# A change to a kernel

A Trainium2 kernel in Tile. Each change is traced through the code before it is run; then its result is given, and at the end why.

## The inputs

From the reference program:

~~~python
D_MODEL = 1024
BATCH = 1
SEQ = 2048
DEPTH = 1
PLE_DIM = 256
EPS = 1e-6
GM_WIDTH = 512
GM_GROUPS = 8
GM_CHUNK = 128
HG_HEADS = 4
HG_KEY = 128
HG_VAL = 128
HG_CHUNK = 64
HG_KW = HG_HEADS * HG_KEY
HG_VW = HG_HEADS * HG_VAL
IN_SPLITS = [GM_WIDTH, GM_WIDTH, HG_KW, HG_KW, HG_VW, HG_VW, D_MODEL, D_MODEL]
IN_COLS = sum(IN_SPLITS)
N_GROUPS = 4
EXP_PER_GROUP = 8
N_EXPERTS = N_GROUPS * EXP_PER_GROUP
TOP_K = 2
D_EXPERT = 512
MOE_BLOCK = 128
kernel_name = "hybrid_gmlp_hgrn2_hmoe_block"
_drawn_inputs = setup_inputs
def setup_inputs(seed: int = 0) -> dict:
    key = jax.random.key(seed)
    ks = jax.random.split(key, 24)
    def nrm(k, shape, scale):
        return jax.random.normal(k, shape, jnp.float32) * scale
    def gain(k, shape):
        return 1.0 + 0.05 * jax.random.normal(k, shape, jnp.float32)
    L = DEPTH
    return {
        "x": nrm(ks[0], (BATCH, SEQ, D_MODEL), 1.0),
        "p": nrm(ks[1], (DEPTH, BATCH, SEQ, PLE_DIM), 1.0),
        "g_mix": gain(ks[2], (L, D_MODEL)),
        "w_in": nrm(ks[3], (L, D_MODEL, IN_COLS), D_MODEL ** -0.5),
        "gm_ln_g": gain(ks[4], (L, GM_WIDTH)),
        "gm_ln_b": nrm(ks[5], (L, GM_WIDTH), 0.02),
        "gm_w_sp": nrm(ks[6], (L, GM_GROUPS, GM_CHUNK, GM_CHUNK), 0.1 * GM_CHUNK ** -0.5),
        "gm_b_sp": gain(ks[7], (L, GM_GROUPS, GM_CHUNK)),
        "w_up_a": nrm(ks[8], (L, GM_WIDTH, D_MODEL), GM_WIDTH ** -0.5),
        "hg_lb_param": gain(ks[9], (L + 1, HG_KW)),
        "hg_norm_g": gain(ks[10], (L, HG_VW)),
        "w_up_b": nrm(ks[11], (L, HG_VW, D_MODEL), HG_VW ** -0.5),
        "w_out": nrm(ks[12], (L, D_MODEL, D_MODEL), D_MODEL ** -0.5),
        "g_ffn": gain(ks[13], (L, D_MODEL)),
        "w_grp": nrm(ks[14], (L, D_MODEL, N_GROUPS), D_MODEL ** -0.5),
        "w_exp": nrm(ks[15], (L, D_MODEL, N_EXPERTS), D_MODEL ** -0.5),
        "w1": nrm(ks[16], (L, N_EXPERTS, D_MODEL, D_EXPERT), D_MODEL ** -0.5),
        "w3": nrm(ks[17], (L, N_EXPERTS, D_MODEL, D_EXPERT), D_MODEL ** -0.5),
        "w2": nrm(ks[18], (L, N_EXPERTS, D_EXPERT, D_MODEL), D_EXPERT ** -0.5),
        "g_ple": gain(ks[19], (L, D_MODEL)),
        "w_pg": nrm(ks[20], (L, D_MODEL, D_MODEL), D_MODEL ** -0.5),
        "w_ple": nrm(ks[21], (L, PLE_DIM, D_MODEL), PLE_DIM ** -0.5),
        "g_final": gain(ks[22], (D_MODEL,)),
    }
def setup_inputs(seed=0):
    import zlib
    import numpy as np
    out = dict(_drawn_inputs(seed))
    spreads = {}
    factors = {'gm_ln_g': 26.176, 'gm_ln_b': 42.9, 'hg_lb_param': 21.832, 'g_ple': 6.708}
    for name, (base, spread) in spreads.items():
        noise = np.random.default_rng([zlib.crc32(name.encode()), seed]).standard_normal(out[name].shape)
        drawn = base * np.exp(spread * noise) if base else spread * noise
        out[name] = __import__('jax').numpy.asarray(drawn.astype(out[name].dtype))
    for name, factor in factors.items():
        out[name] = (out[name] * factor).astype(out[name].dtype)
    return out
~~~

## The kernel

This version passes the check below. Parts that the changes do not touch are left out, as marked.

~~~python
from contextlib import ExitStack
import concourse.bass as bass
import concourse.tile as tile
from concourse import mybir
from concourse._compat import with_exitstack
from concourse.masks import make_identity
F32 = mybir.dt.float32
F32R = mybir.dt.float32r
BF16 = mybir.dt.bfloat16
I32 = mybir.dt.int32
U32 = mybir.dt.uint32
U8 = mybir.dt.uint8
AF = mybir.ActivationFunctionType
OP = mybir.AluOpType
# ... lines 15 to 17 left out
SYNC = mybir.DependencyInfo(mybir.DependencyClass.Sync, mybir.DependencyReason.DATA)
NOSYNC = mybir.DependencyInfo(mybir.DependencyClass.NoSync, mybir.DependencyReason.DATA)
PSUM = bass.MemoryType.PSUM
DRAM = bass.MemoryType.DRAM
T = 2048
D = 1024
KT = D // 128
NT = T // 128
TB = 512
NB = T // TB
MB = TB // 128
GW = 512
HW = 512
NH = 4
PLE = 256
NG = 4
EPG = 8
NE = 32
DE = 512
EPS = 1e-6
BIG = 1e30
GB = 7
RB = 3
# ... lines 41 to 53 stand in the diff
XB = 6
PB = 5
SB = 3
STEPS = "load+30 product+00 add+20 r add+21 r turn+20 product+01 sigmoid-11 squares+20 squares+21 mult-11 r plus-11 r squares-10 squares-11 sigmoid+00 hi+20 hi+21 r r r lo+20 r lo+21 r r mult+00 r plus+00 r store-20"
LAST1 = "product+00 product+01 product+02 sigmoid-11 r r r r r r r r r r r r store-20 mult-11 plus-11 squares-10 squares-11 scale-10 store-10 sigmoid+00 mult+00 plus+00 sigmoid+01 mult+01 plus+01"
LAST2 = "squares-10 gain-10 some-11 part-10 sigmoid-12 mult-12 plus-12 some-12 root-10 ends-10"
PGE = 3
FIRST = "load+00 W3 load+10 load+20 w0 w1 P0 w2 P1 w3 P2 w4 P3 w5 P4 P5 sig P6 add+00 add+01 turn+00 hi+00 lo+00 hi+01 lo+01 P7 w6 w7 product+00 add+10 add+11 turn+10 squares+00 squares+01 squares+10 squares+11 add+20 add+21 both hi+10 lo+10 hi+11 lo+11 product+01 turn+20 sigmoid+00 hi+20 lo+20 hi+21 lo+21 mult+00 plus+00 squares+20 squares+21 load+30 gfin"
POOLG = 3
FILL = "HHHHEFFFFFFFFF"
def bcast_rows(ap, n, parts=128):
    return bass.AP(tensor=ap.tensor, offset=ap.offset, ap=[[0, parts], [1, n]])
def token_rows(vec, tv, pgrp):
    vec.tensor_single_scalar(tv, tv, 1, op=OP.arith_shift_right)
    vec.tensor_scalar(tv, tv, 4.0, pgrp, op0=OP.mult, op1=OP.add)
@with_exitstack
def tile_hybrid_block(ctx: ExitStack, tc: tile.TileContext, a, out):
    nc = tc.nc
    vec, act, pool, pe = nc.vector, nc.scalar, nc.gpsimd, nc.tensor
    x = a["x"][0]
    p_in = a["p"][0, 0]
    w_in = a["w_in"][0]
    out_r = out[0]
    const = ctx.enter_context(tc.tile_pool(name="const", bufs=1))
    dram = ctx.enter_context(tc.tile_pool(name="dram", bufs=1, space=DRAM))
# ... lines 79 to 82 left out
    x1_d = [dram.tile([128, D], F32, name=f"x1_d{m}") for m in range(NT)]
    ps_a = ctx.enter_context(tc.tile_pool(name="ps_a", bufs=4, space=PSUM))
    ps_b = ctx.enter_context(tc.tile_pool(name="ps_b", bufs=4, space=PSUM))
    def mm():
        return ps_a.tile([128, 512], F32, name="pa")
# ... lines 88 to 99 left out
    junk = const.tile([128, 512], BF16, name="junk")
# ... lines 101 to 108 left out
    def rsqrt(y, v, tmp, on_pool=False):
        vec.tensor_scalar(y.bitcast(I32), v.bitcast(I32), -0.5, 1597463007.0, op0=OP.mult, op1=OP.add)
        for _ in range(3):
            if on_pool:
                pool.tensor_tensor(tmp, y, y, op=OP.mult)
                pool.tensor_tensor(tmp, tmp, v, op=OP.mult)
                pool.tensor_scalar(tmp, tmp, -0.5, 1.5, op0=OP.mult, op1=OP.add)
# ... lines 116 to 119 left out
            vec.scalar_tensor_tensor(y, tmp, 1.5, y, op0=OP.add, op1=OP.mult)
    def rms_scale(ss, n, pl, on_pool=False):
# ... lines 122 to 124 left out
        vec.tensor_tensor(tot, ss[:, :, 0], ss[:, :, 1], op=OP.add)
        vec.tensor_scalar(tot, tot, 1.0 / D, EPS, op0=OP.mult, op1=OP.add)
        rsqrt(rs, tot, tmp, on_pool)
        return rs
    with ExitStack() as fin, ExitStack() as route_ctx, ExitStack() as moe_ctx:
        mix_ctx = ExitStack()
        t2 = fin.enter_context(tc.tile_pool(name="t2", bufs=1))
        wple = t2.tile([128, 2, D], F32, name="wple")
        pT = t2.tile([128, 2, TB], F32, name="pT")
        pq = route_ctx.enter_context(tc.tile_pool(name="pq", bufs=1))
        mr = route_ctx.enter_context(tc.tile_pool(name="mr", bufs=1))
        rt = route_ctx.enter_context(tc.tile_pool(name="rt", bufs=1))
        sm = route_ctx.enter_context(tc.tile_pool(name="sm", bufs=2))
        wx = route_ctx.enter_context(tc.tile_pool(name="wx", bufs=8))
        r13 = [fin.enter_context(tc.tile_pool(name="r13a", bufs=4, side="right", reuse_waits="tile"))]
        gran = mix_ctx.enter_context(tc.tile_pool(name="gran", bufs=GB, side="right"))
        wraw = mix_ctx.enter_context(tc.tile_pool(name="wraw", bufs=RB, side="right"))
        mc = mix_ctx.enter_context(tc.tile_pool(name="mc", bufs=1, side="right"))
        wk = mix_ctx.enter_context(tc.tile_pool(name="wk", bufs=UB, side="right"))
        C = {}
        def u(name, dt=F32):
            return wk.tile([128, TB], dt, name=name, tag="u")
        def mcols(name, src, n):
# ... lines 148 to 158 stand in the diff
            if POOLG <= n < POOLG + 3:
                k = min(KT - 1, 2 * (n - POOLG) + 1)
                after(whi, C["h"][k][0])
                after(wlo, C["h"][k][1])
            return hi, lo
        def split(src):
            hi = u("hi", F32R)
            act.activation(hi, src, AF.Copy)
            lo = u("lo", F32R)
            vec.tensor_tensor(lo, src, hi.bitcast(F32), op=OP.subtract)
            return hi, lo
        def fm(w, c0, xs):
            n_k = w.shape[0] // 128
            wv = w.rearrange("(h k p) c -> h p k c", p=128, k=4)
            ps = mm()
            for kh in range(n_k // 4):
                hi, lo = wgran(wv[kh][:, :, c0:c0 + 128], 4, 128)
                for k4 in range(4):
                    k = 4 * kh + k4
                    xhi, xlo = xs[k]
                    pe.matmul(ps, hi[:, k4], xhi, start=k == 0, stop=False)
                    pe.matmul(ps, hi[:, k4], xlo, start=False, stop=False)
                    pe.matmul(ps, lo[:, k4], xhi, start=False, stop=k == n_k - 1)
# ... lines 182 to 203 stand in the diff
            C["hng"] = mcols("hng", a["hg_norm_g"][0], NH)
            lbp = [mcols(f"lbp{i}", a["hg_lb_param"][i], NH) for i in range(2)]
            lbm = mc.tile([128, NH], F32, name="lbm")
            after(vec.tensor_tensor(lbm, lbp[0], lbp[1], op=OP.max), C["h"][-1][1])
            for i in range(2):
                vec.tensor_tensor(lbp[i], lbp[i], lbm, op=OP.subtract)
                act.activation(lbp[i], lbp[i], AF.Exp)
            vec.tensor_tensor(lbm, lbp[0], lbp[1], op=OP.add)
            vec.reciprocal(lbm, lbm)
            C["lb"] = lb = mc.tile([128, NH], F32, name="lb")
            vec.tensor_tensor(lb, lbp[0], lbm, op=OP.mult)
            C["oml"] = oml = mc.tile([128, NH], F32, name="oml")
            vec.tensor_scalar(oml, lb, -1.0, 1.0, op0=OP.mult, op1=OP.add)
            C["moml"] = moml = mc.tile([128, NH], F32, name="moml")
            vec.tensor_scalar(moml, oml, -1.0, None, op0=OP.mult)
            ones = mc.tile([128, 128], F32, name="ones")
            vec.memset(ones, 1.0 / 128.0)
            C["ones"] = mc.tile([128, 128], F32R, name="onesr")
            vec.tensor_copy(C["ones"], ones)
            C["cmask"] = cmask = mc.tile([128, TB], F32, name="cmask")
            vec.memset(cmask, 1.0)
            vec.memset(cmask.rearrange("p (c t) -> p c t", t=64)[:, :, 0:1], 0.0)
# ... lines 226 to 236 left out
            C["S0"] = [[mc.tile([128, 128], F32, name=f"S0_{h}_{i}") for i in range(2)] for h in range(NH)]
            for h in range(NH):
                vec.memset(C["S0"][h][0], 0.0)
        def setup_gmlp():
# ... lines 241 to 261 left out
            for j in range(4):
                for g in range(2):
                    c0 = (2 * j + g) * 64
                    pe.matmul(pt[64 * g:64 * g + 64, j * 128:(j + 1) * 128], lnb[:, c0:c0 + 64],
                              wspT[:, 2 * j + g], start=True, stop=True)
            vec.tensor_tensor(gmB, pt.rearrange("p (j t) -> p j t", j=4), bsp, op=OP.add)
        def setup_route():
            C["gffn"] = gffn = mr.tile([128, D], F32, name="gffn")
            after(nc.sync.dma_start(gffn, bcast_rows(a["g_ffn"][0], D)), C["gran"])
# ... lines 271 to 273 left out
            for w, c0, c1 in ((a["w_grp"][0], 0, NG), (a["w_exp"][0], NG, NG + NE)):
                nc.sync.dma_start(wrf[:, :, c0:c1], w.rearrange("(k p) c -> p k c", p=128))
# ... lines 276 to 286 left out
            C["before"] = before = mr.tile([128, 128], BF16, name="before")
# ... lines 288 to 310 left out
        def load_x(b):
            xs = []
            ss = sm.tile([128, MB, 2], F32, name="ss")
            for m in range(MB):
                r0 = b * TB + m * 128
                hs = []
                for c in range(2):
                    xt = wx.tile([128, TB], F32, name="xt", tag="xt")
                    nc.sync.dma_start(xt, x[r0:r0 + 128, 512 * c:512 * c + 512])
                    act.activation(junk, xt, AF.Square, accum_out=ss[:, m, c:c + 1])
                    hs.append(xt)
                xs.append(hs)
            parts = [((0, 1), rms_scale(ss[:, 0:2], 2, sm)), ((2, 3), rms_scale(ss[:, 2:4], 2, sm))] if b == 0 else \
                [(range(MB), rms_scale(ss, MB, sm))]
            for c in range(2):
                for ms, rs in parts:
                    for m in ms:
                        vec.tensor_scalar(xs[m][c], xs[m][c], rs[:, m - ms[0]:m - ms[0] + 1], None, op0=OP.mult)
            return xs
        def build_h(xs):
            h = []
            for k in range(KT):
                pt = px()
                for m in range(MB):
                    pe.transpose(pt[:, m * 128:(m + 1) * 128], xs[m][k // 4][:, (k % 4) * 128:(k % 4) * 128 + 128],
# ... lines 336 to 338 left out
                hi, lo = t[:, 2 * (k % 2)], t[:, 2 * (k % 2) + 1]
                c0 = act.activation(hi, pt, AF.Copy, scale=gmix[:, k:k + 1])
                c1 = vec.scalar_tensor_tensor(lo, pt, gmix[:, k:k + 1], hi.bitcast(F32), op0=OP.mult, op1=OP.subtract)
                h.append((hi, lo))
                C.setdefault("h", []).append((c0, c1))
            return h
        class Head:
            def __init__(self, b, h, it, h_t):
                self.b, self.h, self.it, self.h_t = b, h, it, h_t
                self.hs = slice(h * 128, (h + 1) * 128)
            def col(self, n):
                return C[n][:, self.h:self.h + 1]
            def forget(self):
                ps = fm(w_in, 1536 + 128 * self.h, self.h_t)
                self.sf = u("sf")
                act.activation(self.sf, ps, AF.Sigmoid)
            def query(self):
                ps = fm(w_in, 1024 + 128 * self.h, self.h_t)
                self.qs = u("qs")
                act.activation(self.qs, ps, AF.Sigmoid)
                vec.tensor_tensor(self.qs, ps, self.qs, op=OP.mult)
            def og(self):
                self.pg = fm(w_in, 2560 + 128 * self.h, self.h_t)
            def og2(self):
                self.so = u("so")
                act.activation(self.so, self.pg, AF.Sigmoid)
            def decay(self):
# ... lines 366 to 368 left out
                vec.tensor_scalar(kk, kk, self.col("moml"), self.col("oml"), op0=OP.mult, op1=OP.add)
                bb = u("bb")
                vec.tensor_tensor_scan(bb, C["cmask"], lf, 0.0, OP.mult, OP.add)
# ... lines 372 to 383 left out
            def att(self):
                pa = px().rearrange("p (m t) -> p m t", m=4)
                for m in range(MB):
                    ms = slice(m * 128, (m + 1) * 128)
                    pe.matmul(pa[:, m, :], self.en[:, ms], self.z[:, ms], start=True, stop=True)
                pk = px()
                for m in range(MB):
                    ms = slice(m * 128, (m + 1) * 128)
                    pe.transpose(pk[:, ms], self.te[:, ms], ident)
                self.kt = u("kt")
                act.activation(self.kt, pk, AF.Copy)
                self.am = C["attm"][self.h % 2]
                vec.copy_predicated(self.am, C["amask"], pa)
            def state(self):
                self.Ss = [C["S0"][self.h][self.b % 2]]
                pd = [px().rearrange("p (m v) -> p m v", m=4) for _ in range(2)]
                for c in range(8):
                    m, r0 = c // 2, (c % 2) * 64
                    pe.matmul(pd[c % 2][:, m], self.kt[r0:r0 + 64, m * 128:(m + 1) * 128],
                              self.it[m][r0:r0 + 64, self.hs], start=True, stop=True)
                sg = [u("sg").rearrange("p (c v) -> p c v", c=4) for _ in range(2)]
                for c in range(8):
                    dst = sg[c // 4][:, c % 4] if c < 7 else C["S0"][self.h][(self.b + 1) % 2]
                    vec.scalar_tensor_tensor(dst, self.Ss[c], self.eb[:, c * 64 + 63:c * 64 + 64], pd[c % 2][:, c // 2],
                                             op0=OP.mult, op1=OP.add)
                    self.Ss.append(dst)
            def read(self):
                self.po = px()
                for m in range(MB):
                    o = self.po[:, m * 128:(m + 1) * 128]
                    pe.matmul(o, self.it[m][:, self.hs], self.am[:, m], start=m == 0, stop=False, skip_group_check=True)
                    for c in range(2):
                        pe.matmul(o[:, 64 * c:64 * c + 64], self.Ss[2 * m + c],
                                  self.z[:, 128 * m + 64 * c:128 * m + 64 * c + 64],
                                  start=False, stop=m == MB - 1 and c == 1, skip_group_check=True)
                self.oq = u("oq")
                act.activation(self.oq, self.po, AF.Square)
                self.sq = split(self.oq)
            def norm(self):
                pm = px()
                for i, part in enumerate(self.sq):
                    pe.matmul(pm, C["ones"], part, start=i == 0, stop=i == 1)
                rr = self.oq
                act.activation(rr, pm, AF.Ln, bias=eps)
                act.activation(rr, rr, AF.Exp, scale=-0.5)
                vec.tensor_tensor(rr, self.po, rr, op=OP.mult)
                vec.scalar_tensor_tensor(rr, rr, self.col("hng"), self.so, op0=OP.mult, op1=OP.mult)
# ... lines 431 to 442 stand in the diff
                t = u("ut")
                act.activation(t, ps, AF.Gelu_apprx_tanh)
                ut.append(t)
                yield
            mv = sm.tile([128, MB, 2], F32, name="mv")
            for m in range(MB):
                st = sm.tile([128, 6], F32, name="st")
                vec.bn_stats(st, vt[m])
                vec.bn_aggr(mv[:, m], st)
            vr = sm.tile([128, MB], F32, name="vr")
            vy = sm.tile([128, MB], F32, name="vy")
            vtmp = sm.tile([128, MB], F32, name="vtmp")
            vec.tensor_scalar(vr, mv[:, :, 1], EPS, None, op0=OP.add)
            rsqrt(vy, vr, vtmp)
            for m in range(MB):
                vec.tensor_scalar(vt[m], vt[m], mv[:, m, 0:1], vy[:, m:m + 1], op0=OP.subtract, op1=OP.mult)
            for j in range(4):
                ps = px()
                for m in range(MB):
                    for g in range(2):
                        c0 = (2 * j + g) * 64
                        pe.matmul(ps[64 * g:64 * g + 64, m * 128:(m + 1) * 128], vt[m][:, c0:c0 + 64],
                                  C["wspT"][:, 2 * j + g], start=True, stop=True)
                t1 = u("t1")
                vec.scalar_tensor_tensor(t1.rearrange("p (m t) -> p m t", t=128),
                                         ps.rearrange("p (m t) -> p m t", t=128), C["lng"][:, j:j + 1],
                                         C["gmB"][:, j:j + 1, :].to_broadcast([128, MB, 128]),
                                         op0=OP.mult, op1=OP.add)
                vec.tensor_tensor(t1, t1, ut[j], op=OP.mult)
                ya.append(split(t1))
            yield
        def gated(w_up, gate0, j, h_t, y):
            ps = fm(w_in, gate0 + 128 * j, h_t)
            s = u("sgate")
            act.activation(s, ps, AF.Sigmoid)
            ps = fm(w_up, 128 * j, y)
            vec.tensor_tensor(s, ps, s, op=OP.mult)
            return s
        scat = []
        def ple_rows(m4, raw):
            nc.sync.dma_start(raw, p_in[m4 * TB:m4 * TB + TB].rearrange("(m p) c -> p m c", p=128))
        def ple_turn(raw, to):
            for k in range(2):
                pp = px()
                for m in range(MB):
                    pe.transpose(pp[:, m * 128:(m + 1) * 128], raw[:, m, k * 128:(k + 1) * 128], ident)
                vec.tensor_copy(to[:, k], pp)
        def ple_tile(m, turned, o, cols=range(2)):
            for c in cols:
                cs = slice(512 * c, 512 * c + 512)
                ps = mm()
                for k in range(2):
                    pe.matmul(ps, turned[:, k, m * 128:(m + 1) * 128], wple[:, k, cs], start=k == 0, stop=k == 1)
                act.activation(o[:, cs], ps, AF.Copy)
        def load_x1(b):
            x1 = []
            for m in range(MB):
                r0 = b * TB + m * 128
                hs = []
                for c in range(2):
                    xr = wx.tile([128, TB], F32, name="x1l", tag="xt") if b + 1 == NB else u("x1")
                    nc.sync.dma_start(xr, x[r0:r0 + 128, 512 * c:512 * c + 512])
                    hs.append(xr)
# ... lines 506 to 522 stand in the diff
                pe.transpose(pt[:, m * 128:(m + 1) * 128], x1[m][k // 4][:, (k % 4) * 128:(k % 4) * 128 + 128], ident)
            g = C["gcol"][:, k:k + 1]
            hi = new("hi", F32R)
            act.activation(hi, pt, AF.Copy, scale=g)
            lo = new("lo", F32R)
            vec.scalar_tensor_tensor(lo, pt, g, hi.bitcast(F32), op0=OP.mult, op1=OP.subtract)
            return hi, lo
        def logits(pl, k, part):
            hi, lo = part
            if k == 0:
                pe.matmul(pl[:100], C["wr"][:, k], hi, start=True, stop=False)
            pe.matmul(pl[:36], C["wr"][:, k, 0:36], lo, start=False, stop=False)
            if k:
                pe.matmul(pl[:100], C["wr"][:, k], hi, start=False, stop=k == KT - 1)
        def router(b, x1, ss, pl, k0, new, new_h):
            pl = pl or mm()
            part = None
            for k in range(k0, KT):
                last, part = part, column(k, x1, new)
                if last:
                    logits(pl, k - 1, last)
                if k == KT - 2:
                    rs = rms_scale(ss, MB, sm)
                if k < KT - 1:
                    yield
            logits(pl, KT - 1, part)
            lt = new("lt")
            act.activation(lt[:100], pl[:100], AF.Copy)
            yield
# ... lines 552 to 554 left out
            yield from route(b, pt, rs)
            for m in range(MB):
                mt = b * MB + m
                hx = new_h()
                for c in range(2):
                    for P in range(2):
                        cs = slice(256 * P, 256 * P + 256)
                        jk = lambda t: t.rearrange("p (j k) -> p j k", k=KT)
                        vec.scalar_tensor_tensor(hx[c][:, cs].rearrange("p (k j) -> p j k", k=KT), jk(x1[m][c][:, cs]),
                                                 rs[:, m:m + 1], jk(C["gffn"][:, 512 * c:512 * c + 512][:, cs]),
                                                 op0=OP.mult, op1=OP.mult)
                    (nc.sync if b + 1 == NB else pool).dma_start(
                        h2_d[mt * 512:(mt + 1) * 512].rearrange("(t P) c -> t P c", P=4)[:, 2 * c:2 * c + 2],
                        hx[c].rearrange("p (P f) -> p P f", P=2))
                yield
        def route(b, pt, rs):
            L = rt.tile([128, MB, 36], F32, name="L")
            act.activation(L, pt[:, :, 0:36], AF.Copy)
            vec.tensor_tensor(L, L, pt[:, :, 64:100], op=OP.add)
# ... lines 574 to 585 left out
            vec.tensor_tensor(ep.rearrange("p m (g e) -> p m g e", g=NG),
                              L[:, :, NG:].rearrange("p m (g e) -> p m g e", g=NG),
                              gq[:, :, :, None].to_broadcast([128, MB, NG, EPG]), op=OP.add)
# ... lines 589 to 600 left out
            vec.tensor_tensor(ab, oh[:, :, 0], oh[:, :, 1], op=OP.add)
            yield
            pr = px().rearrange("p (m c) -> p m c", m=MB)
            for m in range(MB):
                pe.matmul(pr[:, m, 0:NE], C["before"], ab[:, m], start=True, stop=False)
                for mm in range(m):
                    pe.matmul(pr[:, m, 0:NE], C["onesb"], ab[:, mm], start=False, stop=False)
# ... lines 608 to 611 left out
            for j in range(2):
                vec.tensor_reduce(rk[:, :, j], oh[:, :, j], axis=AX.X, op=OP.add)
            ad = rt.tile([128, MB, 2], I32, name="ad")
            vec.scalar_tensor_tensor(ad, rk, float(NE), ef, op0=OP.mult, op1=OP.add)
# ... lines 616 to 623 left out
            for m in range(MB):
                vec.tensor_tensor(C["acc"], C["acc"], ab[:, m], op=OP.add)
# ... lines 626 to 630 left out
            vec.tensor_reduce(pg, ge, axis=AX.X, op=OP.add)
# ... lines 632 to 637 left out
            vec.tensor_scalar(er, ed, 1.0, None, op0=OP.add)
            vec.reciprocal(er, er)
            gs = slice(b * MB, (b + 1) * MB)
# ... lines 641 to 643 left out
            yield
        def u_pair():
            return [u("hx") for _ in range(2)]
# ... lines 647 to 650 left out
        def load_expert(i):
            e = ORDER[i]
            w13, w2 = [], []
            for t in range(4):
                raw = r13[i % 2].tile([128, 2, 2, 512], F32, name="w13r", tag="w13")
                for n in range(2):
                    w = (a["w1"], a["w3"])[n][0, e].rearrange("(p k) c -> p k c", k=KT)
                    ld = nc.sync.dma_start(raw[:, n], w[:, 2 * t:2 * t + 2])
                    if i:
                        behind_rows(ld)
                w13.extend((raw[:, :, 0], raw[:, :, 1]))
                yield
            for k in range(4):
                w2.append(rw.tile([128, D], F32, name="w2r", tag="w2", bufs=W2B))
                ld = nc.sync.dma_start(w2[k], a["w2"][0, e, 128 * k:128 * k + 128])
                if i:
                    behind_rows(ld)
            yield w13, w2
        loading = load_expert(0)
        xs = load_x(0)
        gmix = mcols("gmix", a["g_mix"][0], KT)
        h_t = build_h(xs)
        pend = None
        for b in range(NB):
# ... lines 675 to 685 stand in the diff
            hd = [Head(b, h, it, h_t) for h in range(NH)]
            for step in HGRN.split():
                if step == "G":
                    if b == 0 and "wspT" not in C:
                        setup_gmlp()
                    next(gm, None)
                elif step == "R":
                    next(ro, None)
                else:
                    getattr(hd[int(step[-1])], step[:-1])()
            for _ in ro:
                pass
            for _ in gm:
                pass
            yb = [d.out for d in hd]
            if b == 0:
                setup_route()
            if b + 1 < NB:
                xs = load_x(b + 1)
            else:
                pturn = {1: pT, 2: pq.tile([128, 2, TB], F32, name="pT2"), 3: pT}
                praw = pq.tile([128, MB, PLE], F32, name="praw")
                after(nc.sync.dma_start(wple, a["w_ple"][0].rearrange("(k p) c -> p k c", p=128)), C["gran"])
                for m4 in range(1, 3):
                    ple_rows(m4, praw)
                    ple_turn(praw, pturn[m4])
                ple_rows(3, praw)
            ma = [gated(a["w_up_a"][0], 3072, j, h_t, ya) for j in range(8)]
            x1 = load_x1(b)
            mg = []
            for j in range(8):
                s = gated(a["w_up_b"][0], 4096, j, h_t, yb)
                vec.tensor_tensor(s, ma[j], s, op=OP.add)
                mg.append(split(s))
            if b + 1 < NB:
# ... lines 721 to 731 stand in the diff
                logits(pl, k, part)
            pend = (b, x1, ss, pl, len(parts))
        last = router(*pend, u, lambda: h_pair())
        for _ in range(EARLY):
            next(last)
        pt = px()
        pe.matmul(pt[:, 0:NE], C["onesb"], C["acc"], start=True, stop=True)
        vec.tensor_copy(counts, pt[0:1, 0:NE])
        code = sm.tile([1, 3, NG], F32, name="code")
        for j, top in enumerate((128.0, 160.0, 192.0)):
            bit = C["bits"][:, j]
            vec.scalar_tensor_tensor(bit, pt[0:1, 0:NE], top, bit, op0=OP.is_gt, op1=OP.mult)
            vec.tensor_reduce(code[:, j], bit.rearrange("o (g i) -> o g i", i=EPG), axis=AX.X, op=OP.add)
        vec.tensor_tensor(code[:, 0], code[:, 0], code[:, 1], op=OP.add)
        vec.tensor_tensor(codes, code[:, 0], code[:, 2], op=OP.add)
        mix_ctx.close()
        xe = moe_ctx.enter_context(tc.tile_pool(name="xe", bufs=1, side="right", reuse_waits="tile"))
        rw = moe_ctx.enter_context(tc.tile_pool(name="rw", bufs=1, side="right", reuse_waits="tile"))
        rh_ctx = ExitStack()
        rh = rh_ctx.enter_context(tc.tile_pool(name="rh", bufs=4, side="right", reuse_waits="tile"))
        pgraw = []
        def load_pg(k2, behind=None):
            t = r13[0].tile([128, 2, D], F32, name="pgraw", tag="w13")
            ld = nc.sync.dma_start(t, a["w_pg"][0, 256 * k2:256 * k2 + 256].rearrange("(k p) c -> p k c", p=128))
            if behind:
                after(ld, behind)
            pgraw.extend((t[:, 0], t[:, 1]))
# ... lines 759 to 765 left out
        def gather(g, idx, e=0, step=1):
# ... lines 767 to 772 left out
        def put(y, idx):
            n = D // y.shape[1]
            st = pool.indirect_dma_start(out=y_d.rearrange("r (q c) -> (r q) c", q=n),
                                         out_offset=bass.IndirectOffsetOnAxis(ap=idx, axis=0),
                                         in_=y, in_offset=None, bounds_check=2 * T * n - 1, oob_is_err=False)
            for o in puts:
                tc.declare_no_dep(st.ins, o.ins, reason="rows of other assignments")
            puts.append(st)
        def turn_rows(to, g):
            vec.transpose(to.rearrange("p k (q i) -> p k q i", i=32), g.rearrange("p q (k j) -> p k q j", j=32))
        class Expert:
            def __init__(self, i):
                self.e = ORDER[i]
                self.parts = {}
# ... lines 787 to 798 left out
            def x(self):
                self.xhi = xl.tile([128, KT, 128], F32R, name="xhi", tag="xhi", bufs=2)
                act.activation(self.xhi, self.xr[:, :, 0:128], AF.Copy)
            def y(self):
                self.xlo = xl.tile([128, KT, 128], F32R, name="xlo", tag="xlo", bufs=2)
                vec.tensor_tensor(self.xlo, self.xr[:, :, 0:128], self.xhi.bitcast(F32), op=OP.subtract)
            def raw(self, k):
                return self.w13[k] if k < KT else self.w2[k - KT].rearrange("p (n c) -> p n c", n=2)
            def split(self, name, k):
                return self.kept.get((name, k)) or xe.tile([128, 2, 512], F32R, name=name, tag=name, bufs=SPL)
            def keep(self, ks):
                self.ph = [mm() for _ in range(2)]
                self.kept = {(name, k): self.split(name, k) for k in ks for name in ("ehi", "elo")}
            def hi(self, k):
                t = self.split("ehi", k)
                act.activation(t, self.raw(k), AF.Copy)
                self.parts[k] = t, None
            def lo(self, k):
                hi = self.parts[k][0]
                t = self.split("elo", k)
                vec.tensor_tensor(t, self.raw(k), hi.bitcast(F32), op=OP.subtract)
                self.parts[k] = hi, t
            def P(self, k):
                hi, lo = self.parts.pop(k)
                for w, xp in ((hi, self.xhi), (lo, self.xhi), (hi, self.xlo)):
                    for n in range(2):
                        pe.matmul(self.ph[n], xp[:, k], w[:, n], start=k == 0 and w is hi and xp is self.xhi,
                                  stop=k == KT - 1 and xp is self.xlo)
# ... lines 827 to 834 left out
            def G(self):
                self.ghi = xl.tile([128, 256], F32R, name="ghi", tag="ghi", bufs=1)
                act.activation(self.ghi, self.pt[:, 0:256], AF.Copy)
# ... lines 838 to 840 left out
                act.activation(self.gt, self.pt[:, 256:512], AF.Copy)
            def B(self, k):
                if k == 0:
                    self.py = [px() for _ in range(2)]
                js = slice(128 * (k % 2), 128 * (k % 2) + 128)
                if k < 2:
                    hi, lo = self.parts.pop(KT + k)
                    pairs = [(self.ghi, hi), (self.ghi, lo), (self.glo, hi)]
                else:
                    pairs = [(self.gt, self.raw(KT + k))]
# ... lines 851 to 853 left out
            def Y(self):
                y = xe.tile([128, D], F32, name="y", tag="y", bufs=2)
                for c in range(2):
                    act.activation(y[:, 512 * c:512 * c + 512], self.py[c], AF.Copy)
                put(y, yi[:, self.e:self.e + 1])
            def some(self, s, gaps):
                pa, pt, pz = px(), px(), px()
                for k in range(KT):
                    for q in range(4):
                        pe.matmul(pa[32 * q:32 * q + 32, 0:256], self.xr[:, k, 128 + 32 * s:160 + 32 * s],
                                  self.w13[k][:, :, 128 * q:128 * q + 128], start=k == 0, stop=k == KT - 1,
                                  skip_group_check=True)
# ... lines 866 to 870 left out
                st = xl.tile([128, 128], F32, name="st", tag="sg", bufs=2)
                vec.tensor_copy(st, pt[:, 0:128])
                next(gaps, None)
                for k in range(4):
                    for q in range(4):
                        pe.matmul(pz[32 * q:32 * q + 32, 0:256], st[:, 32 * k:32 * k + 32],
                                  self.w2[k][:, 256 * q:256 * q + 256], start=k == 0, stop=k == 3,
                                  skip_group_check=True)
                yz = xl.tile([128, 256], F32, name="yz", tag="yz", bufs=1)
                act.activation(yz, pz[:, 0:256], AF.Copy)
                put(yz, ym[s][:, self.e:self.e + 1])
            def rest(self):
                e = self.e
                n = nc.values_load(counts[0:1, e:e + 1], min_val=0, max_val=T)
                with tc.For_i(192, n, 128) as r:
# ... lines 886 to 899 left out
                    ph = [mm() for _ in range(2)]
# ... lines 901 to 910 left out
                    py = [px() for _ in range(2)]
# ... lines 912 to 916 left out
                    for c in range(2):
                        act.activation(yr[:, 512 * c:512 * c + 512], py[c], AF.Copy)
                    put(yr, yv)
        def ple():
            for m4 in range(1, NB):
                if m4 == 3:
                    ple_turn(praw, pturn[3])
                for m in range(MB):
# ... lines 925 to 928 left out
                    yield
# ... lines 930 to 947 left out
        for j in range(2):
            vec.tensor_scalar(ym[j], te[:, 4 + j], 4.0, pgrp, op0=OP.mult, op1=OP.add)
        for q in range(4):
            ps = slice(32 * q, 32 * q + 32)
            vec.tensor_copy(yi[ps], te[ps, q])
        for _ in fill:
# ... lines 954 to 956 left out
        r13.append(moe_ctx.enter_context(tc.tile_pool(name="r13b", bufs=4, side="right", reuse_waits="tile")))
        xl = moe_ctx.enter_context(tc.tile_pool(name="xl", bufs=1, reuse_waits="tile"))
# ... lines 959 to 961 left out
        def load(src, top):
            done = len(nc.cur_bb.bb.instructions)
            n = nc.values_load(src, min_val=0, max_val=top)
            loads.extend(nc.cur_bb.bb.instructions[done:])
            return n
        done = len(nc.cur_bb.bb.instructions)
        for k in range(2):
            ex[0].hi(k)
            ex[0].lo(k)
# ... lines 971 to 976 left out
        def do(x, words):
            for word in words.split():
# ... lines 979 to 981 left out
                name = {"h": "hi", "v": "hi", "H": "hi", "l": "lo", "u": "lo", "L": "lo"}.get(name, name)
                getattr(x, name)(*([k] if word[1:] else []))
        def gaps(x, words, label, code, bit):
            for i, some in enumerate(words):
# ... lines 986 to 989 left out
                yield
        with tc.manual_schedule():
            ex[0].keep(())
            do(ex[0], BEGIN)
            for i in range(NE + 1):
# ... lines 995 to 999 left out
                elif now:
                    nc.sync.dma_start(gple, a["g_ple"][0].rearrange("(n p) -> p n", p=128))
                    for k2 in range(PGE):
                        load_pg(k2)
# ... lines 1004 to 1018 left out
                if then:
                    then.keep((2,))
                    begun = dict(then.parts)
                if now:
# ... lines 1023 to 1028 left out
                    if then:
                        then.parts = begun
# ... lines 1031 to 1033 left out
        wg_p = fin.enter_context(tc.tile_pool(name="wg_p", bufs=1, side="right", reuse_waits="tile"))
        fp = fin.enter_context(tc.tile_pool(name="fp", bufs=3, side="right", reuse_waits="tile"))
        fs = fin.enter_context(tc.tile_pool(name="fs", bufs=4, side="right", reuse_waits="tile"))
        gfin = fs.tile([128, D], F32, name="gfin", bufs=1)
        y_v = y_d.rearrange("(m p j) d -> m p j d", p=128, j=2)
        class Tile:
            def __init__(self, mt):
                self.mt = mt
                self.xt = fp.tile([128, D], F32, name="xt", bufs=XB)
                nc.sync.dma_start(self.xt, x1_d[mt])
                self.yt = fp.tile([128, 2, D], F32, name="yt", bufs=2)
                self.load = nc.sync.dma_start(self.yt, y_v[mt])
                if mt >= MB:
                    self.pt = fp.tile([128, D], F32, name="pt", bufs=PB)
                    nc.sync.dma_start(self.pt, ple_d[mt])
                self.ps, self.sg = [], {}
                ends = CUTS if mt + 1 == NT else (0, 512, D)
                self.cs = [slice(*e) for e in zip(ends, ends[1:])]
                self.ws = [e.stop - e.start for e in self.cs]
            def add(self, j):
                vec.scalar_tensor_tensor(self.xt, self.yt[:, j], gate[:, self.mt, j:j + 1], self.xt,
                                         op0=OP.mult, op1=OP.add)
            def squares(self, c):
                if c == 0:
                    self.ss = fs.tile([128, 4], F32, name="ss", bufs=6)
                act.activation(junk, self.xt[:, 512 * c:512 * c + 512], AF.Square, accum_out=self.ss[:, c:c + 1])
            def some(self, c):
                act.activation(junk[:, 0:self.ws[c]], self.xt[:, self.cs[c]], AF.Square, accum_out=self.ss[:, c:c + 1])
            def scale(self, n):
                for _ in scales([self]):
                    pass
            def part(self, n):
                v = self.ss[:, 3:4]
                vec.tensor_scalar(v, self.ss[:, 0:1], self.ss[:, 1:2], 1.0 / D, op0=OP.add, op1=OP.mult)
                vec.tensor_scalar(v, v, EPS, None, op0=OP.add)
            def root(self, n):
                v, y, tmp = (fs.tile([128, 1], F32, name=name, bufs=6) for name in ("rv", "ry", "rt"))
                vec.scalar_tensor_tensor(v, self.ss[:, 2:3], 1.0 / D, self.ss[:, 3:4], op0=OP.mult, op1=OP.add)
                rsqrt(y, v, tmp)
                self.rs = y
            def turn(self, n):
# ... lines 1075 to 1077 left out
                for k2 in range(2):
                    pp = px().rearrange("p (k c) -> p k c", k=4)
                    for k4 in range(4):
                        k = 4 * k2 + k4
                        pe.transpose(pp[:, k4], self.xt[:, k * 128:(k + 1) * 128], ident)
                    self.pp.append(pp)
            def hi(self, k2):
                act.activation(self.hhi[:, 4 * k2:4 * k2 + 4], self.pp[k2], AF.Copy)
            def lo(self, k2):
                ks = slice(4 * k2, 4 * k2 + 4)
                vec.tensor_tensor(self.hlo[:, ks], self.pp[k2], self.hhi[:, ks].bitcast(F32), op=OP.subtract)
            def product(self, c):
                cs = self.cs[c]
                ps = mm()[:, 0:self.ws[c]]
                for k in range(KT):
                    hi, lo = wpg[k]
                    pe.matmul(ps, self.hhi[:, k], hi[:, cs], start=k == 0, stop=False)
                    pe.matmul(ps, self.hhi[:, k], lo[:, cs], start=False, stop=False)
                    pe.matmul(ps, self.hlo[:, k], hi[:, cs], start=False, stop=k == KT - 1)
                self.ps.append(ps)
            def sigmoid(self, c):
                self.sg[c] = fp.tile([128, 512], F32, name="sg", bufs=SB)[:, 0:self.ws[c]]
                act.activation(self.sg[c], self.ps[c], AF.Sigmoid, scale=self.rs)
            def mult(self, c):
                vec.tensor_tensor(self.sg[c], self.sg[c], (self.pt if self.mt >= MB else done[self.mt])[:, self.cs[c]],
                                  op=OP.mult)
            def plus(self, c):
                o = self.xt[:, self.cs[c]]
                vec.tensor_tensor(o, o, self.sg[c], op=OP.add)
            def gain(self, n):
                vec.tensor_tensor(self.xt[:, 0:512], self.xt[:, 0:512], gfin[:, 0:512], op=OP.mult)
            def ends(self, n):
                cs = slice(0, 512), slice(512, D)
                act.activation(self.xt[:, cs[0]], self.xt[:, cs[0]], AF.Copy, scale=self.rs)
                vec.scalar_tensor_tensor(self.xt[:, cs[1]], self.xt[:, cs[1]], self.rs, gfin[:, cs[1]],
                                         op0=OP.mult, op1=OP.mult)
                for c in cs:
                    nc.sync.dma_start(out_r[self.mt * 128:(self.mt + 1) * 128, c], self.xt[:, c])
            def store(self, n):
                vec.scalar_tensor_tensor(self.xt, self.xt, self.rs, gfin, op0=OP.mult, op1=OP.mult)
                pool.dma_start(out_r[self.mt * 128:(self.mt + 1) * 128], self.xt)
        def scales(ts):
            n = len(ts)
            v, y, tmp = (fs.tile([128, n], F32, name=name, bufs=6) for name in ("rv", "ry", "rt"))
            for i, t in enumerate(ts):
                vec.tensor_tensor(v[:, i:i + 1], t.ss[:, 0:1], t.ss[:, 1:2], op=OP.add)
                t.rs = y[:, i:i + 1]
            yield
            vec.tensor_scalar(v, v, 1.0 / D, EPS, op0=OP.mult, op1=OP.add)
            yield
            vec.tensor_scalar(y.bitcast(I32), v.bitcast(I32), -0.5, 1597463007.0, op0=OP.mult, op1=OP.add)
            yield
            for _ in range(3):
                vec.tensor_tensor(tmp, y, y, op=OP.mult)
                yield
                vec.scalar_tensor_tensor(tmp, tmp, -0.5, v, op0=OP.mult, op1=OP.mult)
                yield
                vec.scalar_tensor_tensor(y, tmp, 1.5, y, op0=OP.add, op1=OP.mult)
                yield
        ts, done, wpg, turn = {}, [], [], None
        def step(mt, word):
# ... lines 1139 to 1143 left out
            elif word == "sig":
                act.activation(junk[:, 0:1], eps, AF.Sigmoid)
            elif word[0] == "W":
                load_pg(int(word[1:]), ts[0].load)
            elif word[0] == "w":
                k = int(word[1:])
                hi = wg_p.tile([128, D], F32R, name=f"pghi{k}")
                lo = wg_p.tile([128, D], F32R, name=f"pglo{k}")
                g = gple[:, k:k + 1]
                if k in POOLK:
                    pool.tensor_scalar(pgraw[k], pgraw[k], g, None, op0=OP.mult)
                    act.activation(hi, pgraw[k], AF.Copy)
                    pool.tensor_tensor(lo, pgraw[k], hi.bitcast(F32), op=OP.subtract)
                else:
                    act.activation(hi, pgraw[k], AF.Copy, scale=g)
                    vec.scalar_tensor_tensor(lo, pgraw[k], g, hi.bitcast(F32), op0=OP.mult, op1=OP.subtract)
                wpg.append((hi, lo))
# ... lines 1161 to 1165 left out
            else:
                name, i, n = word[:-3], mt + int(word[-3:-1]), int(word[-1])
# ... lines 1168 to 1173 left out
        for mt in range(NT + 1):
            turn = scales([ts[i] for i in (mt - 2, mt + 1) if i in ts]) if mt > 0 else None
            for word in (LAST2 if mt == NT else LAST1 if mt == NT - 1 else STEPS if mt else FIRST).split():
                if word == "both":
                    for _ in scales([ts[0], ts[1]]):
                        pass
                else:
                    step(mt, word)
        in_order(begun)
_INS = ["x", "p", "g_mix", "w_in", "gm_ln_g", "gm_ln_b", "gm_w_sp", "gm_b_sp", "w_up_a", "hg_lb_param",
        "hg_norm_g", "w_up_b", "w_out", "g_ffn", "w_grp", "w_exp", "w1", "w3", "w2", "g_ple", "w_pg",
# ... lines 1185 to 1201 left out
~~~

## The check

Each version is built for the chip and then run in the instruction-level simulator with its race detector on. The run must end, and the outputs must be finite and agree with the reference within bounds. A version can fail by a data race, a semaphore race, a deadlock, NaN or inf, wrong values, a read of memory that it has not written, or a refusal by the build. The simulator fills memory that was never written with NaN and refuses most reads of bytes that still belong to an earlier tile. Tile gives a tile its slot at its first write; tiles of one tag take their slots in the order in which the code first writes them, while other ready work may be reordered; a deadlock over slots is found when the kernel is built.

## Change 1, to the kernel above

~~~diff
--- before.py
+++ after.py
@@ -41,13 +41,13 @@
 UB = 30
 SPL = 5
 W2B = 8
-HGRN = "forget0 R query0 R decay0 og0 R og20 forget1 R att0 query1 state0 decay1 og1 read0 R og21 forget2 R R R norm0 att1 query2 decay2 og2 state1 forget3 read1 R norm1 att2 og22 og3 query3 R state2 decay3 R G og23 att3 G read2 G state3 norm2 G read3 norm3"
+HGRN = "forget0 R query0 R decay0 og0 R og20 forget1 R att0 query1 state0 decay1 og1 read0 R og21 forget2 R R R norm0 att1 query2 decay2 og2 state1 forget3 read1 R norm1 att2 og22 og3 query3 R state2 decay3 R og23 G att3 G read2 G state3 norm2 G read3 norm3"
 BEGIN = "P0 h2 l2 P1"
 GAPS = "h2 P0 l2", "P1"
 PART = "n h3 T G l3 P2 B0 X h4 l4 B1 h5 l5 x B2 h6 l6 y B3 h7 l7 P3 P4 Y v0 u0 m P5 v1 u1 P6 H0 L0 P7 H1 L1 S"
 ORDER = [EPG * g + i for i in range(EPG) for g in (0, 1, 3, 2)]
 EARLY = 4
-E0 = 0, 0, 2, 2
+EARLYW = 4
 LASTP = 2
 POOLK = 7,
 CUTS = 0, 512, 768, 1024
@@ -148,11 +148,11 @@
             t = mc.tile([128, n], F32, name=name)
             nc.sync.dma_start(t, src.rearrange("(n p) -> p n", p=128))
             return t
-        def wgran(src, n2, n3):
-            raw = wraw.tile([128, n2, n3], F32, name="wraw", tag="wraw")
+        def wgran(src, *n):
+            raw = wraw.tile([128, *n], F32, name="wraw", tag="wraw")
             C["gran"] = nc.sync.dma_start(raw, src)
-            hi = gran.tile([128, n2, n3], F32R, name="whi", tag="whi")
-            lo = gran.tile([128, n2, n3], F32R, name="wlo", tag="wlo")
+            hi = gran.tile([128, *n], F32R, name="whi", tag="whi")
+            lo = gran.tile([128, *n], F32R, name="wlo", tag="wlo")
             n = C["n"] = C.get("n", -1) + 1
             whi = act.activation(hi, raw, AF.Copy)
             wlo = (pool if n < POOLG else vec).tensor_tensor(lo, raw, hi.bitcast(F32), op=OP.subtract)
@@ -182,22 +182,17 @@
             return ps
         def tm(w, c0, xs, between=None):
             n_k = w.shape[0] // 128
-            wv = w.rearrange("(h k p) c -> h p k c", p=128, k=2)
-            ps = [mm() for _ in range(2)]
-            for kh in range(n_k // 2):
-                hi, lo = wgran(wv[kh][:, :, c0:c0 + 256], 2, 256)
-                if between and kh == 1:
+            ps = [mm() for _ in range(MB)]
+            for k in range(n_k):
+                hi, lo = wgran(w[128 * k:128 * k + 128, c0:c0 + 512], 512)
+                if between and k == 2:
                     between()
-                for k2 in range(2):
-                    k = 2 * kh + k2
-                    xhi, xlo = xs[k]
-                    for m in range(MB):
-                        o = ps[m // 2][:, (m % 2) * 256:(m % 2) * 256 + 256]
-                        s = slice(m * 128, m * 128 + 128)
-                        st = k == 0 and m % 2 == 0
-                        pe.matmul(o, xhi[:, s], hi[:, k2], start=st, stop=False, skip_group_check=True)
-                        pe.matmul(o, xhi[:, s], lo[:, k2], start=False, stop=False, skip_group_check=True)
-                        pe.matmul(o, xlo[:, s], hi[:, k2], start=False, stop=k == n_k - 1, skip_group_check=True)
+                xhi, xlo = xs[k]
+                for m in range(MB):
+                    s = slice(m * 128, m * 128 + 128)
+                    pe.matmul(ps[m], xhi[:, s], hi, start=k == 0, stop=False)
+                    pe.matmul(ps[m], xhi[:, s], lo, start=False, stop=False)
+                    pe.matmul(ps[m], xlo[:, s], hi, start=False, stop=k == n_k - 1)
             return ps
         mc.tile([128, 1024], F32, name="gap")
         def setup_hgrn():
@@ -431,12 +426,11 @@
                 self.out = split(rr)
         def gmlp(h_t, ya):
             vt = [u("vt") for _ in range(MB)]
-            for cg in range(2):
-                ps = tm(w_in, 512 + 256 * cg, h_t)
-                for m in range(MB):
-                    act.activation(vt[m][:, cg * 256:cg * 256 + 256], ps[m // 2][:, (m % 2) * 256:(m % 2) * 256 + 256],
-                                   AF.Gelu_apprx_tanh)
-                yield
+            ps = tm(w_in, 512, h_t)
+            for m in range(MB):
+                act.activation(vt[m], ps[m], AF.Gelu_apprx_tanh)
+            yield
+            yield
             ut = []
             for f in range(4):
                 ps = fm(w_in, 128 * f, h_t)
@@ -506,17 +500,13 @@
                 x1.append(hs)
             return x1
         def out_proj(b, mg, x1, ss, between):
-            for cg in range(4):
-                c = cg // 2
-                ps = tm(a["w_out"][0], 256 * cg, mg, lambda: between(cg))
+            for c in range(2):
+                ps = tm(a["w_out"][0], 512 * c, mg, lambda: between(c))
                 for m in range(MB):
-                    d = x1[m][c][:, (cg % 2) * 256:(cg % 2) * 256 + 256]
-                    vec.tensor_tensor(d, d, ps[m // 2][:, (m % 2) * 256:(m % 2) * 256 + 256], op=OP.add)
-                if cg % 2:
-                    for m in range(MB):
-                        mt = b * MB + m
-                        (pool if b + 1 < NB or c == 0 else nc.sync).dma_start(x1_d[mt][:, 512 * c:512 * c + 512], x1[m][c])
-                        act.activation(junk, x1[m][c], AF.Square, accum_out=ss[:, m, c:c + 1])
+                    mt = b * MB + m
+                    vec.tensor_tensor(x1[m][c], x1[m][c], ps[m], op=OP.add)
+                    (pool if b + 1 < NB or c == 0 else nc.sync).dma_start(x1_d[mt][:, 512 * c:512 * c + 512], x1[m][c])
+                    act.activation(junk, x1[m][c], AF.Square, accum_out=ss[:, m, c:c + 1])
         def column(k, x1, new):
             pt = px()
             for m in range(MB):
@@ -675,11 +665,9 @@
             if b == 0:
                 setup_hgrn()
             it = [u("it") for _ in range(MB)]
-            for cg in range(2):
-                ps = tm(w_in, 2048 + 256 * cg, h_t)
-                for m in range(MB):
-                    act.activation(it[m][:, cg * 256:cg * 256 + 256], ps[m // 2][:, (m % 2) * 256:(m % 2) * 256 + 256],
-                                   AF.Copy)
+            ps = tm(w_in, 2048, h_t)
+            for m in range(MB):
+                act.activation(it[m], ps[m], AF.Copy)
             ya = []
             gm = gmlp(h_t, ya)
             ro = router(*pend, u, u_pair) if pend else iter(())
@@ -721,11 +709,11 @@
                 h_t = build_h(xs)
             ss = sm.tile([128, MB, 2], F32, name="ss1")
             parts = []
-            def columns(cg):
-                if b + 1 == NB:
-                    for _ in range(E0[cg]):
+            def columns(c):
+                if b + 1 == NB and c == 1:
+                    for _ in range(EARLYW):
                         next(loading)
-                    parts.extend(column(k, x1, u) for k in {2: range(4), 3: range(4, 6)}.get(cg, ()))
+                    parts.extend(column(k, x1, u) for k in range(4))
             out_proj(b, mg, x1, ss, columns)
             pl = mm() if parts else None
             for k, part in enumerate(parts):
~~~

### Trace

1. Hunks in order.
 - `HGRN`: `og23` moves before the first `G`. This touches head 3's `pg` (pool `ps_a`, 4 banks) and `so` (tag `u`).
 - Constants: `E0 = 0, 0, 2, 2` becomes `EARLYW = 4`. `EARLY = 4` stands as context.
 - `wgran`: variable shape; raw, hi and lo tiles of tags `wraw` and `whi`/`wlo`.
 - `tm`: four `ps_a` tiles instead of two, 512 columns, one k per granule, `between` at k == 2.
 - `gmlp`: one `tm` for `vt`, followed by two yields.
 - `out_proj`: two column groups of 512, with the add, store and squares for each m.
 - `it`: one `tm` of 512 columns.
 - `columns`: at c == 1 only, four loader steps and four columns instead of six.

2. `wgran` shapes. `fm` still passes 4, 128, giving [128, 4, 128]. `tm` passes 512, giving [128, 512]. The old form was [128, 2, 256]. Each is 512 × 4 = 2048 bytes per partition, so slots keep their size. The source `w[128k:128k+128, c0:c0+512]` is [128, 512]. The names `whi`/`wlo` and the POOLG ties are unaffected in form: granule n ties to `C["h"][2*(n-POOLG)+1]`, clamped to 7. This closes.

3. Does the matmul stay legal? The output is `ps[m]`, [128, 512] F32 = 2048 bytes, exactly one bank. The Trainium skill's PSUM page limits a matmul output to one bank. `start=k == 0` sits on the first product of each bank, which holds one group only, so no second `first_mm` clears a partial sum. The old code started only at even m because two groups shared a bank. The last stop is at k = n_k - 1 = 7. This closes.

4. Can four `ps_a` tiles be had at each `tm`?
 - `it`: it precedes the heads. `pend` carries `pl = None` for b = 0, 1, 2, since `parts` is empty, so the router has not yet taken a bank.
 - `gmlp`: `og3` takes `pg`, and `og23` now reads it before `G`, so head 3 holds nothing. For the router's `pl` with k0 = 0, the loop yields at k = 0..6 (7 yields). The eighth `next` copies `lt`. R tokens before the first `G` number 1 (forget0), 2, 3, 4 (forget1), 5 (read0), 6, 7, 8, 9 (read1), 10, 11. So `pl` was read at the eighth, and the bank is free.
 - `out_proj`: `columns` uses `column`, whose transposes write a `pt` from `px()`. `pl = mm()` comes after `out_proj`.
 No slot cycle shows here.

5. `gmlp` yields. Trip 1 runs `tm` and the four Gelus; trip 2 does nothing; trip 3 runs the first `fm`. The drain `for _ in gm` finishes it. `vt[m]` is written whole, [128, 512], before `bn_stats`. This closes.

6. `out_proj` trips. At c = 0 the adds complete `x1[m][0]`. At c = 1, k = 2, `columns(1)` runs `column(k)` for k = 0..3, reading `x1[m][k // 4]` = `x1[m][0]`, columns 0..511. That tile was finished and is not touched at c = 1. Early `u` tiles: 8 beside 16 of `mg`, against 12 beside 16 before. `loading` is stepped 4 times, the same as 0+0+2+2. The four `r13a` slots match. These close.

7. `parts` now has 4 entries instead of 6. `pend = (b, x1, ss, pl, len(parts))`, so the last router starts with k0 = 4. Question: does `for _ in range(EARLY): next(last)` still reach the same point?
 Before, with k0 = 6:
 - next 1: column 6, `rms_scale`, yield.
 - next 2: column 7, logits 6 and 7, `lt`, yield.
 - next 3: into `route`, through `ab`, yield.
 - next 4: the ranks, `vec.tensor_tensor(C["acc"], C["acc"], ab[:, m], op=OP.add)` for m = 0..3, gates, yield.
 After, with k0 = 4:
 - next 1: column 4, yield.
 - next 2: column 5, logits 4, yield.
 - next 3: column 6, logits 5, `rms_scale`, yield.
 - next 4: column 7, logits 6 and 7, `lt`, yield.
 The generator stops before `yield from route(b, pt, rs)`. Unseen yields in `route` could only put it further from the `acc` update, never nearer.

8. What follows at once is `pe.matmul(pt[:, 0:NE], C["onesb"], C["acc"], start=True, stop=True)` and `vec.tensor_copy(counts, pt[0:1, 0:NE])`. In code order this reads `acc` without block 3: 1536 of 2048 tokens, 3072 of 4096 assignments. The mean per expert is 96 instead of 128. Tile tracks dependencies in code order, so the later add is a write after this read. No schedule restores the missing 1024 assignments.

9. Consequence. `code` takes `is_gt` against 128, 160 and 192, and `rest` runs `tc.For_i(192, n, 128)` up to the short count. With a true mean of 128, about half the experts exceed 128, while with counts averaging 96 most of them read at or below it. The `some` pieces for slots 128..159 and 160..191 are then not selected, and their `put` into `y_d` does not happen. Those assignments' rows of `y_d` are written nowhere else in the printed lines. Does anything clear `y_d`? No printed line does; left-out lines cannot be judged.

10. The reader is `nc.sync.dma_start(self.yt, y_v[mt])`, which takes both rows of every token. It is followed by `vec.scalar_tensor_tensor(self.xt, self.yt[:, j], gate[...], self.xt, ...)`. Unwritten rows hold NaN in the simulator, and the load reads them.

11. Further damage from the same stop. `mix_ctx.close()` now falls between the write of `lt` (a `u` tile of `wk`) and its likely reader in lines 552 to 554, which are left out. The `H` words of `FILL` look like further router steps; if so, four now cover `route` and only two of the four row stores. The fill loop is left out too. Either could bring a build refusal or a stale read first, but neither is shown.

12. Weighing. The four-bank `tm`, the moved `og23` and the `x1` reads hold. The unchanged `EARLY = 4` against k0 = 4 is certain on every schedule: expert counts omit the last block. Overflow rows are skipped and unwritten `y_d` rows are read into the sum. The expected form is NaN. Less likely are a refusal by the build (a deadlock) over `lt` after its pool closes, or finite wrong values if `y_d` is cleared somewhere unseen.

Verdict before the run: it produces NaN or inf (chance of passing: 4 in 100).

### Result

The version produced NaN or inf.

~~~text
NonfiniteError: h2_d_60 has 13312 nan elements, 92.85714285714286% of the runs that the gather moves
~~~

## Trying a fix

Steps 7 and 11 found it: k0 is now 4, but `EARLY = 4` stayed. The four likely `H` steps then leave two row stores missing, so a gather from `h2_d_60` meets 13312 NaN elements, 92.857% of its runs. The two added router steps need `EARLY = 6`.

~~~diff
--- before.py
+++ after.py
@@ -47,5 +47,5 @@
 PART = "n h3 T G l3 P2 B0 X h4 l4 B1 h5 l5 x B2 h6 l6 y B3 h7 l7 P3 P4 Y v0 u0 m P5 v1 u1 P6 H0 L0 P7 H1 L1 S"
 ORDER = [EPG * g + i for i in range(EPG) for g in (0, 1, 3, 2)]
-EARLY = 4
+EARLY = 6
 EARLYW = 4
 LASTP = 2
~~~

Six steps run columns 4 to 7 and the whole of `route`, so `acc` holds all blocks before the counts, and the fill steps again meet the four row stores. Any unseen yield in `route` cancels, because the old start took the same ones. Columns 4 and 5 now take `u` tiles after `out_proj`, when `mg` is free. The version already built, which speaks for its slots; a left-out use of `EARLY` or a late race remains possible. Chance of passing: 88 in 100.

The patched version passed the check.

The run confirms that `EARLY = 6` lets the check pass, and the patched version was not run on a chip. The patch cures the fault: two more router steps stand before the read of `acc`, as k0 = 4 requires. It gives up no part of the change. The try guessed at the fill loop when it gave each `H` one router step. The fill loop and the body of `gather` are left out, so the link from the two missing row stores to the NaN in `h2_d_60` is inferred; the printed lines and the run show only that the start was two router steps short. The run does not test the moved `og23` or the wider `tm` alone.

## Why change 1 failed

Tile takes dependencies in code order, so a reader traced before its writer gets no dependency on it. A fixed number of `next` calls on a generator therefore decides which writes a later reader sees. Before the change, k0 = 6 and `EARLY = 4` agreed: the calls ended past route's update of `acc`. A chip would be harmed too (not run): `counts` would omit block 3, and, if each `H` is one router step, the gather would take whatever DRAM holds in the rows not yet stored.

The trace in hindsight. Step 7 decided it: the recount of `EARLY` against k0 = 4 holds, as do the 11 R steps of step 4 and the 1536 tokens of step 8.

Step 12 is false in expecting the first NaN where "unwritten `y_d` rows are read into the sum": the run stopped at a gather from `h2_d`, before any final sum. Step 11 had named the missing row stores, resting on the unseen fill loop, and left them as a side risk.

The result settles that no build refusal over `lt` came first. Whether `y_d` is cleared stays open. The short `counts` of step 8 is a real second fault by the code. The patched version lacks it, since six calls reach the `acc` update.

To carry over. When a change alters how much work a generator finds already done, recount each fixed number of `next` calls on it. Check which writes each later reader, such as a gather or a count, now precedes.
